# A change to a kernel

A Trainium2 kernel in raw Bass. Each change is traced through the code before it is run; then its result is given, and at the end why.

## The inputs

From the reference program:

~~~python
D_MODEL = 1024
BATCH = 1
SEQ = 512
DEPTH = 1
D_MIX = D_MODEL
D_HGRN = D_MIX // 2
HGRN_HEAD_DIM = 128
HGRN_HEADS = D_HGRN // HGRN_HEAD_DIM
HGRN_CHUNK = 64
D_ATTN = D_MIX - D_HGRN
ATTN_HEAD_DIM = 64
ATTN_HEADS = D_ATTN // ATTN_HEAD_DIM
DILATED_PATTERNS = ((128, 1), (512, 4), (2048, 16))
D_IN_PROJ = 4 * D_HGRN + 3 * D_ATTN
N_EXPERTS = 32
TOP_K = 4
D_EXPERT = D_MODEL
SWIGLU_ALPHA = 1.702
SWIGLU_LIMIT = 7.0
MOE_BLOCK = 128
NORM_EPS = 1e-6
kernel_name = 'hymba_hgrn2_dilated_moe_block'
_drawn_inputs = setup_inputs
def setup_inputs(seed: int = 0) -> dict:
    key = jax.random.key(seed)
    ks = jax.random.split(key, 16)
    f32 = jnp.float32
    nrm = lambda k, shape, scale: jax.random.normal(k, shape, f32) * scale
    return {
        'x': jax.random.normal(ks[0], (BATCH, SEQ, D_MODEL), f32),
        'norm1_g': 1.0 + nrm(ks[1], (DEPTH, D_MODEL), 0.02),
        'w_in': nrm(ks[2], (DEPTH, D_MODEL, D_IN_PROJ), D_MODEL ** -0.5),
        'hgrn_lb_logits': nrm(ks[3], (DEPTH + 1, D_HGRN), 0.5),
        'hgrn_norm_g': 1.0 + nrm(ks[4], (DEPTH, D_HGRN), 0.02),
        'attn_norm_g': 1.0 + nrm(ks[5], (DEPTH, D_ATTN), 0.02),
        'w_out': nrm(ks[6], (DEPTH, D_MIX, D_MODEL), D_MIX ** -0.5),
        'norm2_g': 1.0 + nrm(ks[7], (DEPTH, D_MODEL), 0.02),
        'router_w': nrm(ks[8], (DEPTH, D_MODEL, N_EXPERTS), D_MODEL ** -0.5),
        'router_b': nrm(ks[9], (DEPTH, N_EXPERTS), 0.01),
        'w_up': nrm(ks[10], (DEPTH, N_EXPERTS, D_MODEL, 2 * D_EXPERT), D_MODEL ** -0.5),
        'b_up': nrm(ks[11], (DEPTH, N_EXPERTS, 2 * D_EXPERT), 0.01),
        'w_down': nrm(ks[12], (DEPTH, N_EXPERTS, D_EXPERT, D_MODEL), D_EXPERT ** -0.5),
        'b_down': nrm(ks[13], (DEPTH, N_EXPERTS, D_MODEL), 0.01),
        'final_norm_g': 1.0 + nrm(ks[14], (D_MODEL,), 0.02),
    }
def setup_inputs(seed=0):
    import zlib
    import numpy as np
    out = dict(_drawn_inputs(seed))
    spreads = {}
    factors = {'hgrn_norm_g': 3.163, 'b_up': 8.0, 'b_down': 8.0, 'final_norm_g': 2.872}
    for name, (base, spread) in spreads.items():
        noise = np.random.default_rng([zlib.crc32(name.encode()), seed]).standard_normal(out[name].shape)
        drawn = base * np.exp(spread * noise) if base else spread * noise
        out[name] = __import__('jax').numpy.asarray(drawn.astype(out[name].dtype))
    for name, factor in factors.items():
        out[name] = (out[name] * factor).astype(out[name].dtype)
    return out
~~~

## The kernel

This version passes the check below. Parts that the changes do not touch are left out, as marked.

~~~python
import math
from contextlib import ExitStack
import numpy as np
import concourse.bass as bass
from concourse import mybir
F32 = mybir.dt.float32
F32R = mybir.dt.float32r
I32 = mybir.dt.int32
ALU = mybir.AluOpType
ACT = mybir.ActivationFunctionType
AX = mybir.AxisListType
P = 128
SEQ = 512
TT = SEQ // P
D = 1024
DK = D // P
HALF = D // 2
# ... lines 18 to 22 left out
NE = 32
TOPK = 4
NF = 2 * D
# ... lines 26 to 34 left out
UPC = DK
DNC = DK // 2
# ... lines 37 to 40 left out
def shape_constants():
    p = np.arange(P)[:, None]
    f = np.arange(P)[None, :]
    cols = {}
    cols["ident"] = (p == f) * 1.0
    cols["ones"] = np.ones((P, P))
    cols["before"] = (p < f) * 1.0
    cols["iota"] = np.broadcast_to(f, (P, P)) * 1.0
    blocks = []
    for delta in range(TT - 1, -1, -1):
        d = P * delta + p - f
        count = np.zeros((P, P))
        for window, dil in PATTERNS:
            count += (d >= 0) & (d % dil == 0) & (d // dil <= window // dil)
        blocks.append(np.where(count > 0, np.log(np.maximum(count, 1)) * DH ** 0.5, NEG))
    cols["pairs"] = np.concatenate(blocks, 1)
    cols["chunk_causal"] = ((p // CH == f // CH) & (p <= f)) * 1.0
    cols["chunk_go"] = np.broadcast_to((np.arange(SEQ) % CH != 0)[None, :], (P, SEQ)) * 1.0
# ... lines 59 to 66 stand in the diff
    at, where = 0, {}
    for name, a in cols.items():
        where[name] = (at, at + a.shape[1])
        at += a.shape[1]
    return np.concatenate(list(cols.values()), 1).astype(np.float32), where
def hybrid_moe_block(nc, x, norm1_g, w_in, lb_logits, hgrn_g, attn_g, w_out, norm2_g, router_w,
# ... lines 73 to 77 left out
    normed_dram = nc.dram_tensor("normed_rows", (SEQ + P, D), F32, kind="Internal").ap()
    acc_dram = nc.dram_tensor("residual_rows", (SEQ + P, D), F32, kind="Internal").ap()
    ctx = ExitStack()
    with ctx:
        sems = {}
        def S(name):
            if name not in sems:
                sems[name] = ctx.enter_context(nc.semaphore(name))
            return sems[name]
        top = [16512]
        def at(name, shape, dt=F32):
            size = int(np.prod(shape[1:])) * 4
# ... lines 90 to 94 left out
        def cst(name):
            a, b = where[name]
            return C[:, a:b]
        ident, ones = cst("ident"), cst("ones")
        fm0 = top[0]
        bias_hl = at("bias_hl", [64, NF + D], F32R)
        pos_t = at("pos_t", [P, TT, NE + 2])
        vals_t = at("vals_t", [P, TT, NE + 2, 2])
        row_t = at("row_t", [P, NE + 2], I32)
        gate_t = at("gate_t", [P, NE + 2])
# ... lines 105 to 109 left out
        def over(name, shape, offset, dt=F32):
            return nc.alloc_sbuf_tensor_at(name, shape, dt, offset=offset)
        X = at("x_rows", [P, TT, D])
        ht0 = top[0]
        HT = at("h_T", [P, DK, SEQ])
        wb0 = top[0]
        Wb = at("w_buf", [P, 2, DK, 512])
# ... lines 117 to 122 left out
        v0 = top[0]
# ... lines 124 to 127 left out
        oa0 = top[0]
        OA = at("attn_rows", [P, TT, HALF])
        rw_sb = at("router_w_sb", [P, DK, NE])
        hg0 = top[0]
# ... lines 132 to 144 left out
        HX = over("h_high", [P, DK, SEQ], ht0, F32R)
        HL = over("h_low", [P, DK, SEQ], shared, F32R)
        WPH = over("w_in_high", [P, 4, DK, P], wb0, F32R)
        WPL = over("w_in_low", [P, 4, DK, P], wb0 + 16384, F32R)
        WPR = over("w_in_raw", [P, 2, DK, P], oa0)
        XN = over("x_scaled", [P, TT, D], fk0)
        junk = over("x_sq", [P, D], g0)
        ZR = over("zero_rows", [P, D], hg0)
        E = over("scores", [P, 2, 1280], fk0)
        PTs = over("probs_T", [P, 2, 1280], fk0 + 10240)
# ... lines 155 to 165 stand in the diff
        slot_at = [(hg0 if n < 6 else fk0 - 6 * 8192 if n < 9 else fk0 - RAW * 8192) + n * 8192 for n in range(RAW)]
        raw = [over(f"w_raw{n}", [P, NF], slot_at[n]) for n in range(RAW)]
        wl = [over(f"w_low{n}", [P, NF], slot_at[n], F32R) for n in range(RAW)]
        assert fk0 + 3 * 8192 <= g0
        wh = over("w_high", [P, SPL, NF], g0, F32R)
        assert g0 + SPL * 8192 <= hg0
        top[0] = shared
        XG = at("gathered", [P, D])
        xh = at("x_high", [P, DK, P], F32R)
        xl = at("x_low", [P, DK, P], F32R)
        gl0 = top[0]
        GL = at("glu", [P, D])
        LN = at("lin", [P, D])
        SG = at("sig", [P, D])
        ah = at("a_high", [P, DK, P], F32R)
        al0 = top[0]
        al = at("a_low", [P, DK, P], F32R)
        y0 = top[0]
        Y = at("y_rows", [P, D])
# ... lines 185 to 193 left out
        assert top[0] <= fk0 - 3 * 8192
        SEL = over("slot_sel", [P, TT, P], y0)
        FU = over("up_fold", [P, NF], gl0 + 4096, F32R)
        FY = over("down_fold", [P, D], y0, F32R)
        FM = over("fold", [P, P], fm0, F32R)
        items = over("item_work", [P, 2, MAXX, NE], gl0 + 4096)
        itw = over("block_work", [P, 1 + 2 * TT, NE], gl0 + 8192)
        itf2 = over("item_small", [P, MAXX], gl0 + 8192 + 1536)
        TA = over("turn_sel", [P, TOPK, TT, P], gl0 + 4096)
        TB = over("turn_vals", [P, TOPK, TT, NE, 2], gl0)
        TW = over("turn_work", [P, TOPK, TT, NE], al0)
        TP = over("turn_pos_work", [P, TOPK, TT, NE], al0 + 2048)
        order_work = over("order_work", [P, 6 * NE], al0)
        XF = over("final_rows", [P, TT, D], shared)
        GF = over("final_g_rows", [P, D], shared + 16384)
        YF = over("final_out", [P, TT, D], shared + 16384 + 4096)
        PS = ctx.enter_context(nc.psum_tensor("psum", [P, 8, 512], F32))
# ... lines 211 to 222 left out
        rtmp = small[:, 192:224]
# ... lines 224 to 232 left out
        jobs = [("vec",)] + [("hT", k) for k in range(DK)]
# ... lines 234 to 287 left out
        T = PS[:, 6:8, :].rearrange("p b (k m) -> p (b k) m", m=P)
        Tflat = PS[:, 6:8, :].rearrange("p b f -> p (b f)")
# ... lines 290 to 293 left out
        t_full, t_free = S("t_full"), S("t_free")
        sel_ready, idxg_ready, idxs_ready = S("sel_ready"), S("idxg_ready"), S("idxs_ready")
        slot_ready, turns_ready = S("slot_ready"), S("turns_ready")
        gathered, acc_added, blocks_added = S("gathered"), S("acc_added"), S("blocks_added")
        xh_ready, ah_ready, bsu_ready, bsd_ready = S("xh_ready"), S("ah_ready"), S("bsu_ready"), S("bsd_ready")
# ... lines 299 to 301 left out
        order_ready, ids_ready = S("order_ready"), S("ids_ready")
# ... lines 303 to 314 left out
        FIRST = Chunks(0, 0, 0)
        SECOND = Chunks(0, 0, UPC)
        END = Chunks(0, 0, UPC + NC * (NE - 1))
        THIRD = Chunks(0, 0, UPC + NC)
        LAST = Chunks(0, 0, UPC + NC * (NE - 2))
        def big_chunks(i):
            return Chunks(i, 2 * NC, UPC + 2 * NC)
        def small_chunks(i):
# ... lines 323 to 333 stand in the diff
        @block.sync
        def _(sp):
            xv = x.rearrange("(t p) d -> p t d", p=P)
            for i in range(TT):
# ... lines 338 to 345 left out
            for c in range(4 * len(GORDER)):
                if c == 2:
                    sp.wait_ge(S("zero_rows"), 1)
                    sp.dma_start(acc_dram[SEQ:SEQ + P, :], ZR[:, :]).then_inc(S("zeros_out"), 16)
                    sp.dma_start(normed_dram[SEQ:SEQ + P, :], ZR[:, :]).then_inc(S("zeros_out"), 16)
                if c == 6:
                    for n in range(2):
                        sp.dma_start(bias_raw[n * NE:(n + 1) * NE, 0:NF], b_up).then_inc(S("bias_in"), 16)
                        sp.dma_start(bias_raw[n * NE:(n + 1) * NE, NF:NF + D], b_down).then_inc(S("bias_in"), 16)
# ... lines 355 to 366 left out
            def load(q, n, m, e):
# ... lines 368 to 370 left out
                if kind == "up":
                    src = w_up[bass.ds(e, 1), c * P:(c + 1) * P, :].rearrange("e p n -> p (e n)")
                    dst = raw[q.slot(m, RAW)][:, :]
                else:
                    src = w_down[bass.ds(e, 1), 2 * c * P:2 * (c + 1) * P, :].rearrange("e (p t) n -> p (e t n)", t=2)
# ... lines 376 to 383 left out
            for n in range(6):
                load(FIRST, n, n, 0)
            sp.wait_ge(S("attn_read"), AH)
            sp.dma_start(G2[:, :], norm2_g.to_broadcast([P, D])).then_inc(S("g2_in"), 16)
            load(FIRST, 6, 6, 0)
            load(FIRST, 7, 7, 0)
            load(SECOND, 0, 0, 1)
            accv = acc_dram[0:SEQ, :].rearrange("(t p) d -> p t d", p=P)
            norv = normed_dram[0:SEQ, :].rearrange("(t p) d -> p t d", p=P)
            for i in range(TT):
                for n in range(2):
                    freed(sp, "x2", i, n)
# ... lines 396 to 402 stand in the diff
            def expert_at(n):
                return sp.value_load(ID[0:1, bass.ds(n, 1)], min_val=0, max_val=NE - 1)
            sp.wait_ge(ids_ready, 1)
            e2 = expert_at(2)
# ... lines 407 to 416 left out
            with sp.Fori(0, MAXX) as j:
                with sp.If(nx > j):
                    ex = sp.value_load(CNT[0:1, bass.ds(j + MAXX, 1)], min_val=0, max_val=NE - 1)
                    step(over_chunks(j), ex, ex)
            sp.wait_ge(blocks_added, nx + (NE + 1))
            sp.dma_start(GF[:, :], final_g.rearrange("(o d) -> o d", o=1).to_broadcast([P, D])).then_inc(S("gf_in"), 16)
# ... lines 423 to 428 left out
            sp.wait_ge(S("stored"), 16 * TT)
        @block.gpsimd
        def _(pool):
            pool.memset(warm[:, 0:1], 1.0).then_inc(S("warm"), 1)
# ... lines 433 to 439 stand in the diff
                pool.wait_ge(idxg_ready, g + 1)
                pool.sem_inc(S("gathers_begun"), 1)
                pool.indirect_dma_start(XG[0:rows, :], None, normed_dram, bass.IndirectOffsetOnAxis(IDXG[0:rows, 0:1], 0)
                                        ).then_inc(gathered, 16)
            def scatter(q, col, rows=P):
                pool.tensor_copy(IDXS[:, 0:1], row_t[:, bass.ds(col, 1)]).then_inc(idxs_ready, 1)
                pool.wait_ge(y_ready, q + 1)
                pool.wait_ge(idxs_ready, q + 1)
                pool.sem_inc(S("scatters_begun"), 1)
                pool.indirect_dma_start(acc_dram, bass.IndirectOffsetOnAxis(IDXS[0:rows, 0:1], 0), Y[0:rows, :], None,
                                        compute_op=ALU.add).then_inc(acc_added, 16)
                pool.wait_ge(acc_added, (q + 1) * 16)
                pool.sem_inc(blocks_added, 1)
            def expert_at(n):
                return pool.value_load(ID[0:1, bass.ds(n, 1)], min_val=0, max_val=NE)
            pool.wait_ge(S("zeros_out"), 32)
            pool.wait_ge(S("acc_out"), 16 * TT)
# ... lines 457 to 468 stand in the diff
            scatter(0, 0)
            gather(4, expert_at(4), use_x(3), PH)
            with pool.Fori(0, PAIRS) as i:
                scatter(i * 2 + 1, expert_at(i * 2 + 1))
                gather(i * 2 + 5, expert_at(i * 2 + 5), use_x(i * 2 + 4))
                scatter(i * 2 + 2, expert_at(i * 2 + 2), PH)
                gather(i * 2 + 6, expert_at(i * 2 + 6), use_x(i * 2 + 5), PH)
            scatter(NE - 3, expert_at(NE - 3))
            scatter(NE - 2, expert_at(NE - 2), PH)
            scatter(NE - 1, expert_at(NE - 1))
            pool.wait_ge(S("items_ready"), 1)
# ... lines 480 to 487 stand in the diff
            act.activation(r, mean, ACT.Sqrt).then_inc(S("root"), 1)
        def hgrn_exps(act, h):
            b = h % 2
            if h >= 2:
# ... lines 492 to 501 left out
        def _(act):
# ... lines 503 to 522 left out
            for k in range(DK):
# ... lines 524 to 596 left out
            def cast(q, n, m):
                act.wait_ge(raw_landed[q.slot(m, RAW)], (q.turn(m, RAW) + 1) * 16)
                if q.starts(m) >= SPL:
                    act.wait_ge(chunk_used, q.count(m, 1 - SPL))
                act.activation(wh[:, q.slot(m, SPL), :], raw[q.slot(m, RAW)][:, :], ACT.Copy).then_inc(wh_ready, 1)
            def x_high(use, rows=P):
                act.wait_ge(t_full, use + 1)
                act.activation(xh[:, :, 0:rows], T[:, :, 0:rows], ACT.Copy).then_inc(xh_ready, 1)
            def a_high(use, rows=P):
                act.wait_ge(t_full, use + 1)
                act.activation(ah[:, :, 0:rows], T[:, :, 0:rows], ACT.Copy, scale=1.0 / ALPHA).then_inc(ah_ready, 1)
# ... lines 608 to 625 left out
            def gated(q, column, rows=P):
                act.wait_ge(y_full, q + 1)
                act.wait_ge(blocks_added, q + 1)
                act.activation(Y[0:rows, :], Yflat[0:rows, :], ACT.Copy, scale=gate_t[0:rows, bass.ds(column, 1)]).then_inc(y_ready, 1)
            def expert_at(n):
                return act.value_load(ID[0:1, bass.ds(n, 1)], min_val=0, max_val=NE - 1)
            def bias_row(buf, row, done, cols=P):
                act.activation(buf[:, 0:cols], ones[0:64, 0:cols], ACT.Copy, scale=row).then_inc(done, 1)
            def of_expert(e):
                return cst("expert_row")[0:64, bass.ds(e, 1)]
            def of_place(n):
                return ES[:, bass.ds(n, 1)]
            def big_step(p, q, fold, y_col):
                for n in range(NC):
                    if n == 1:
                        up_low_rows(p - 1, q.count(UPC - 1 - NC, 1))
                    if n == 3:
                        x_high(use_x(p))
                        silu_half(fold)
                        bias_row(BSU, of_place(p), bsu_ready)
                    if n == 6:
                        gated(p - 2, y_col)
                    if n == 8:
                        a_high(use_a(p - 1), PH)
                        bias_row(BSD2, of_place(p - 1), bsd_ready, PH)
                    cast(q, n, n)
            def small_step(p, q, y_col, half_rows):
                for n in range(NC):
                    if n == 1:
                        silu(p - 1, q.count(UPC - 1 - NC, 1))
                    if n == 3:
                        x_high(use_x(p), PH)
# ... lines 658 to 667 left out
                    cast(q, n, n)
# ... lines 669 to 675 left out
            cast(FIRST, 0, 0)
            for i in range(TT):
                for n in range(2):
                    freed(act, "x2", i, n)
                    c = slice(n * 512, (n + 1) * 512)
                    act.activation(H2[:, i, c], X[:, i, c], ACT.Square, accum_out=ss2[:, i, n:n + 1]).then_inc(S("ss2"), 1)
                    if i and n == 0:
# ... lines 683 to 701 stand in the diff
            for n in range(SPL - 1, UPC):
                cast(FIRST, n, n)
            for n in range(NC):
                if n == 2:
                    bias_row(BSU, of_expert(1), bsu_ready)
                if n == 3:
                    act.wait_ge(chunk_used, FIRST.count(UPC - 1, 1))
                    x_high(X1)
                    silu(0, FIRST.count(UPC - 1, 1))
# ... lines 711 to 713 left out
                cast(SECOND, n, n)
            act.wait_ge(ids_ready, 1)
            small_step(2, THIRD, 0, False)
            with act.Fori(0, PAIRS) as i:
                big_step(i * 2 + 3, big_chunks(i), i, expert_at(i * 2 + 1))
                small_step(i * 2 + 4, small_chunks(i), expert_at(i * 2 + 2), True)
            big_step(NE - 1, LAST, PAIRS, expert_at(NE - 3))
            e30, e31 = expert_at(NE - 2), expert_at(NE - 1)
            cast(END, UPC, 0)
            silu(NE - 1, END.count(UPC - 1 - NC, 1))
            for n in range(UPC + 1, NC):
                cast(END, n, n - UPC)
# ... lines 726 to 732 left out
            with act.Fori(0, MAXX) as j:
                with act.If(nx > j):
                    q = over_chunks(j)
                    ex = act.value_load(CNT[0:1, bass.ds(j + MAXX, 1)], min_val=0, max_val=NE - 1)
                    bias_row(BSU, of_expert(ex), bsu_ready)
                    bias_row(BSD, of_expert(ex), bsd_ready)
                    x_high(j * 3 + (OVER + 1))
                    for n in range(UPC):
                        cast(q, n, n)
                    silu(j + NE, q.count(UPC - 1, 1))
                    a_high(j * 3 + (OVER + 2))
                    for n in range(UPC, NC):
                        cast(q, n, n)
# ... lines 746 to 752 left out
        def _(dve):
            link_count = [0]
            def link(ins):
                link_count[0] += 1
                ins.then_inc(S("dve_link"), 1)
                dve.wait_ge(S("dve_link"), link_count[0])
# ... lines 759 to 772 left out
            refined(r1, ss1, rtmp[:, 0:TT]).then_inc(S("r1"), 1)
# ... lines 774 to 920 left out
            for h in range(AH):
# ... lines 922 to 936 left out
                if h == AH - 1:
                    link(refined(ra[:, 0:EARLY], ssa[:, 0:EARLY], rtmp[:, 0:EARLY]))
# ... lines 939 to 949 left out
            link(refined(ra[:, EARLY:], ssa[:, EARLY:], rtmp[:, EARLY:AH * TT]))
# ... lines 951 to 955 left out
            def row_mean(i):
                dve.wait_ge(S("ss2"), 2 * i + 2)
                link(dve.tensor_scalar(mean2[:, i:i + 1], ss2[:, i, 0:1], ss2[:, i, 1:2], None, ALU.add))
                mean_eps(mean2[:, i:i + 1], mean2[:, i:i + 1], D)
            def row_root(i):
                link(refined(r2[:, i:i + 1], mean2[:, i:i + 1], rtmp[:, 0:1]))
            def normed(i):
                dve.scalar_tensor_tensor(H2[:, i, :], X[:, i, :], r2[:, i:i + 1], G2[:, :], ALU.mult, ALU.mult).then_inc(S("h2_rows"), 1)
# ... lines 964 to 969 left out
            def choose(t):
                tile = slice(t * NE, (t + 1) * NE)
                logit, fourth, allowed, same = LG[:, 0, tile], top8[:, t, TOPK - 1:TOPK], rt[:, 0, t:t + 1], rtmp[:, 8:8 + TOPK]
# ... lines 973 to 979 left out
                link(dve.tensor_tensor_scan(LG[:, 4, tile], ones[:, 0:NE], LG[:, 3, tile], 0.0, ALU.mult, ALU.add))
# ... lines 981 to 983 left out
            def split(q, m):
                dve.wait_ge(wh_ready, q.count(m, 1))
                dve.tensor_tensor(wl[q.slot(m, RAW)][:, :], raw[q.slot(m, RAW)][:, :],
                                  wh[:, q.slot(m, SPL), :].bitcast(F32), ALU.subtract).then_inc(wl_ready, 1)
            dve.wait_ge(S("rb_in"), 16)
            dve.wait_ge(S("g2_in"), 16)
            for i in range(TT):
# ... lines 991 to 997 left out
                    router_half(i)
                row_mean(i)
                if i:
                    choose(i - 1)
# ... lines 1002 to 1009 stand in the diff
            dve.wait_ge(S("selected"), TT)
            link(dve.scalar_tensor_tensor(LG[:, 5, :], bank("pos")[:, 0:TT * NE], 1.0, LG[:, 2, :], ALU.add, ALU.mult))
            for i in range(TT):
                dve.tensor_scalar(SEL[:, i, :], cst("iota"), LG[:, 5, i * NE:i * NE + 1], -1.0, ALU.subtract, ALU.is_equal
                                  ).then_inc(sel_ready, 1)
# ... lines 1015 to 1025 stand in the diff
            def gates():
                dve.wait_ge(S("lg_exp"), 1)
                link(dve.tensor_tensor(LG[:, 1, :], LG[:, 1, :], LG[:, 2, :], ALU.mult))
                link(dve.tensor_reduce(rt[:, 1, :], lgv(1), AX.X, ALU.add))
# ... lines 1030 to 1035 stand in the diff
                link(dve.tensor_reduce(key_col, diag[0:NE, :], AX.X, ALU.add))
                link(dve.tensor_scalar(diag[0:NE, 2:NE], key_row[0:NE, 2:NE], key_col, None, ALU.is_gt))
                link(dve.tensor_reduce(rank, diag[0:NE, 2:NE], AX.X, ALU.add))
                link(dve.tensor_scalar(is_small, rank, float(SMALLS), cst("free")[0:NE, 0:1], ALU.is_ge, ALU.mult))
                link(dve.tensor_scalar(place, rank, 2.0, 3.0, ALU.mult, ALU.add))
                link(dve.scalar_tensor_tensor(place, is_small, -float(2 * SMALLS + 1), place, ALU.mult, ALU.add))
                link(dve.tensor_scalar(place, place, cst("free")[0:NE, 0:1], cst("free")[0:NE, 1:2], ALU.mult, ALU.add))
                link(dve.tensor_scalar(perm[0:NE, :], cst("iota")[0:NE, 0:NE + 1], place, None, ALU.is_equal))
                dve.tensor_scalar(diag[0:NE, :], ident[0:NE, 0:NE], is_small, None, ALU.mult).then_inc(order_ready, 1)
                link(dve.tensor_scalar(BSU2[:, PH:P], ones[0:64, 0:PH], 0.0, None, ALU.mult))
                link(dve.tensor_scalar(BSD2[:, PH:P], ones[0:64, 0:PH], 0.0, None, ALU.mult))
                link(dve.tensor_copy(FM[PH:P, 0:PH], ident[PH:P, PH:P]))
                link(dve.tensor_copy(FM[PH:P, PH:P], ident[PH:P, 0:PH]))
            def ordered():
                dve.wait_ge(S("order_full"), 1)
                link(dve.memset(ID[:, NE:NE + 1], NE))
                link(dve.tensor_copy(ES[:, :], Yflat[0:64, 64:64 + NE + 1]))
                link(dve.tensor_copy(small_row[:, :], Yflat[:, 128:128 + NE]))
                dve.tensor_scalar(ID[:, 0:NE], Yflat[:, 0:NE], float(SEQ), None, ALU.add).then_inc(ids_ready, 1)
            def overflow_items():
# ... lines 1056 to 1061 left out
                link(dve.tensor_tensor_scan(last, ones[:, 0:NE], ext, 0.0, ALU.mult, ALU.add))
                before, ends = items[:, 0, :, :], items[:, 1, :, :]
                lasts = last.unsqueeze(1).broadcast_to([P, MAXX, NE])
                link(dve.tensor_tensor(before, lasts, spread(cst("item"), NE), ALU.is_le))
# ... lines 1066 to 1068 left out
                link(dve.scalar_tensor_tensor(block_off[:, :], block_off[:, :], -1.0, cst("item"), ALU.add, ALU.subtract))
                link(dve.tensor_scalar(block_off[:, :], block_off[:, :], -float(P), None, ALU.mult))
                experts = cst("iota")[:, 0:NE].unsqueeze(1).broadcast_to([P, MAXX, NE])
# ... lines 1072 to 1082 left out
                link(dve.tensor_tensor(vals_t[:, :, 0:NE, 0:1].rearrange("p t e o -> p t (e o)"), spread(cst("tok"), NE), place_of, ALU.subtract))
# ... lines 1084 to 1086 left out
            def make_sel(col, offset=None):
                for i in range(TT):
                    p_col = pos_t[:, i, bass.ds(col, 1)]
                    if offset is None:
                        ins = dve.tensor_scalar(SEL[:, i, :], cst("iota"), p_col, None, ALU.is_equal)
                    else:
                        ins = dve.tensor_scalar(SEL[:, i, :], cst("iota"), p_col, offset, ALU.subtract, ALU.is_equal)
                    ins.then_inc(sel_ready, 1)
            def slot_rows(use, col):
                dve.wait_ge(t_full, use + 1)
                dve.tensor_tensor(row_t[:, bass.ds(col, 1)], Tflat[:, 0:1], cst("dump_row")[:, 0:1], ALU.add
                                  ).then_inc(slot_ready, 1)
                dve.tensor_copy(gate_t[:, bass.ds(col, 1)], Tflat[:, 1:2]).then_inc(t_free, 1)
            def turn_values():
                sel, pos = LG[:, 2, :], LG[:, 7, :]
                link(dve.tensor_scalar(pos, LG[:, 5, :], -1.0, None, ALU.add))
                link(dve.tensor_tensor_scan(LG[:, 4, :], cst("tile_go"), sel, 0.0, ALU.mult, ALU.add))
                link(dve.tensor_tensor(LG[:, 4, :], LG[:, 4, :], sel, ALU.mult))
                grid = TW.rearrange("p k t e -> p k (t e)")
                turn = cst("iota")[:, 1:1 + TOPK].unsqueeze(2).broadcast_to([P, TOPK, TT * NE])
# ... lines 1107 to 1115 left out
            def turn_sels():
                dve.tensor_tensor(TA.rearrange("p k t m -> p (k t) m"), cst("iota").unsqueeze(1).broadcast_to([P, TOPK * TT, P]),
                                  spread(turn_pos, P), ALU.is_equal).then_inc(S("turn_sels"), 1)
            def turn_rows():
                dve.wait_ge(t_full, TURNS + 1)
# ... lines 1121 to 1127 stand in the diff
                dve.tensor_tensor(xl[:, :, :].rearrange("p k m -> p (k m)"), Tflat,
                                  xh[:, :, :].rearrange("p k m -> p (k m)").bitcast(F32), ALU.subtract).then_inc(t_free, 1)
            def x_low_half(g):
                dve.wait_ge(xh_ready, g + 1)
                dve.tensor_tensor(xh[:, :, PH:P], T[:, :, 0:PH], xh[:, :, 0:PH].bitcast(F32), ALU.subtract).then_inc(t_free, 1)
            def a_low(q):
                dve.wait_ge(ah_ready, q + 1)
                dve.scalar_tensor_tensor(al[:, :, :].rearrange("p k m -> p (k m)"), Tflat, 1.0 / ALPHA,
                                         ah[:, :, :].rearrange("p k m -> p (k m)").bitcast(F32), ALU.mult, ALU.subtract
                                         ).then_inc(t_free, 1)
            def a_low_half(q):
                dve.wait_ge(ah_ready, q + 1)
                dve.scalar_tensor_tensor(ah[:, :, PH:P], T[:, :, 0:PH], 1.0 / ALPHA, ah[:, :, 0:PH].bitcast(F32),
                                         ALU.mult, ALU.subtract).then_inc(t_free, 1)
            def bias_row(buf, row, done, cols=P):
                dve.tensor_scalar(buf[:, 0:cols], ones[0:64, 0:cols], row, None, ALU.mult).then_inc(done, 1)
            def of_expert(e):
                return cst("expert_row")[0:64, bass.ds(e, 1)]
            def swiglu(q, rows=P):
                dve.wait_ge(lin_ready, q + 1)
                dve.tensor_scalar(LN[0:rows, :], LN[0:rows, :], LIMIT + 1.0, 1.0 - LIMIT, ALU.min, ALU.max).then_inc(lin_clipped, 1)
                dve.wait_ge(u_free, q + 1)
                dve.wait_ge(lin_clipped, q + 1)
                dve.scalar_tensor_tensor(GL[0:rows, :], SG[0:rows, :], SILU_LIMIT, LN[0:rows, :], ALU.min, ALU.mult).then_inc(a_ready, 1)
            def big_step(p, q):
                for n in range(NC):
                    if n == 3:
                        x_low(p)
                        swiglu(p - 1, PH)
                    if n == 8:
                        a_low_half(p - 1)
                    split(q, n)
            def small_step(p, q):
                for n in range(NC):
                    if n == 1:
                        swiglu(p - 1)
                    if n == 3:
                        x_low_half(p)
# ... lines 1166 to 1180 stand in the diff
            turn_sels()
            split(FIRST, 5)
            turn_rows()
            split(FIRST, 6)
            split(FIRST, 7)
            for n in range(NC):
# ... lines 1187 to 1196 stand in the diff
            small_step(2, THIRD)
            with dve.Fori(0, PAIRS) as i:
                big_step(i * 2 + 3, big_chunks(i))
                small_step(i * 2 + 4, small_chunks(i))
            big_step(NE - 1, LAST)
            split(END, 0)
            swiglu(NE - 1)
            for n in range(1, DNC):
                split(END, n)
# ... lines 1206 to 1208 left out
            with dve.Fori(0, MAXX) as j:
                with dve.If(nx > j):
                    ex = dve.value_load(CNT[0:1, bass.ds(j + MAXX, 1)], min_val=0, max_val=NE - 1)
                    q = over_chunks(j)
                    dve.wait_ge(blocks_added, j + NE + 1)
                    make_sel(ex, block_off[:, bass.ds(j, 1)])
                    slot_rows(j * 3 + OVER, 0)
                    x_low(j + NE)
                    for n in range(UPC):
                        split(q, n)
                    swiglu(j + NE)
                    a_low(j + NE)
                    for n in range(UPC, NC):
                        split(q, n)
            dve.wait_ge(S("gf_in"), 16)
            for i in range(TT):
                dve.wait_ge(S("ssf"), i + 1)
                mean_eps(ss1[:, i:i + 1], ss1[:, i:i + 1], D)
                link(refined(r1[:, i:i + 1], ss1[:, i:i + 1], rtmp[:, 0:1]))
# ... lines 1228 to 1230 left out
        def _(pe):
# ... lines 1232 to 1243 left out
            for k in range(DK):
# ... lines 1245 to 1252 left out
            def project(g, j):
                c = 4 * GORDER.index(g) + j
                rows = g in ("v", "av")
                pe.wait_ge(S("w_in_low"), c - j + 4 if rows else c + 1)
                o = begin(g, j)
                for k in range(DK):
                    if c == 0:
                        freed(pe, "hT", k)
                    for h_part, w_part in ((HL, WPH), (HX, WPH), (HX, WPL)):
                        if rows:
# ... lines 1263 to 1300 left out
            def hgrn_outputs(h):
# ... lines 1302 to 1305 left out
                for i in range(TT):
                    pe.matmul(o[:, i, :], A[:, b, i, :], V[:, i, h * P:(h + 1) * P], start=(i == 0), stop=False,
                              skip_group_check=True)
                for c in range(1, NCH):
                    r = slice(c % 4 * CH, (c % 4 + 1) * CH)
                    ins = pe.matmul(o[r, c // 4, :], QB[:, b, c * CH:(c + 1) * CH], ST[:, c, :], start=False, stop=(c == NCH - 1),
                                    skip_group_check=True)
# ... lines 1313 to 1379 left out
            def attn_share(i, n):
                o = begin("x2", i, n)
                for k in range(HH, DK):
                    ins = pe.matmul(o, HT[:, k, i * P:(i + 1) * P], Wb[:, n, k, :], start=(k == HH), stop=(k == DK - 1))
# ... lines 1384 to 1391 left out
            def logits(i):
# ... lines 1393 to 1395 left out
                for k in range(DK):
                    ins = pe.matmul(o, H2T[:, i % 2, k, :], rw_sb[:, k, :], start=(k == 0), stop=(k == DK - 1))
                ins.then_inc(full_sem("lg", i), 1)
            def places(t):
# ... lines 1400 to 1403 left out
                pe.matmul(counts_of[:, t, :], cst("before"), sel, start=(t == 0), stop=False, skip_group_check=True)
                ins = pe.matmul(counts_of[:, t + 1:, :], ones, sel.unsqueeze(1).broadcast_to([P, TT - t, NE]), start=False,
                                stop=(t == TT - 1), skip_group_check=True)
# ... lines 1407 to 1425 left out
            def select(n, use, col):
                pe.wait_ge(sel_ready, n * TT + TT)
                pe.wait_ge(t_free, use)
                for i in range(TT):
                    ins = pe.matmul(Tflat[:, 0:2], SEL[:, i, :], vals_t[:, i, bass.ds(col, 1), :].rearrange("p a b -> p (a b)"),
                                    start=(i == 0), stop=(i == TT - 1))
                ins.then_inc(t_full, 1)
            def turns():
                pe.wait_ge(S("turn_sels"), 1)
                pe.wait_ge(t_free, TURNS)
                for i in range(TT):
                    for k in range(TOPK):
                        ins = pe.matmul(Tflat[:, 0:2 * NE], TA[:, k, i, :], TB[:, k, i, :, :].rearrange("p e o -> p (e o)"),
                                        start=(i + k == 0), stop=(i + k == TT + TOPK - 2))
                ins.then_inc(t_full, 1)
            def order():
                pe.wait_ge(order_ready, 1)
                pe.matmul(Yflat[:, 0:NE], cst("tok")[0:NE, 0:1].broadcast_to([NE, P]), perm[0:NE, 0:NE], start=True, stop=True)
# ... lines 1444 to 1450 stand in the diff
                for k in range(DK):
                    ins = pe.transpose(T[:, k, 0:rows], XG[0:rows, k * P:(k + 1) * P], ident[0:rows, 0:rows])
                ins.then_inc(t_full, 1)
            def a_transposed(q, use, rows=P):
                pe.wait_ge(a_ready, q + 1)
                pe.wait_ge(t_free, use)
                if rows < P:
                    pe.sem_inc(S("half_turns"), 1)
                for k in range(DK):
                    at_k = k // 2 * 2 * P + k % 2
                    ins = pe.transpose(T[:, k, 0:rows], GL[0:rows, at_k:at_k + 2 * P - 1:2], ident[0:rows, 0:rows])
                ins.then_inc(t_full, 1)
# ... lines 1463 to 1472 left out
            def up(p, sel=None):
                pe.wait_ge(bsu_ready, p + 1)
                pe.wait_ge(t_free, use_x(p) + 1)
# ... lines 1476 to 1487 left out
            def up_fold(fold):
                pe.wait_ge(u_half, fold + 1)
                for j in range(4):
                    ins = pe.matmul(U[:, j, :], FM[PH:P, :], FU[PH:P, j * 512:(j + 1) * 512], start=False, stop=True, skip_group_check=True)
                ins.then_inc(u_folded, 1)
            def down(p, a_use):
                pe.wait_ge(t_free, a_use + 1)
                if not isinstance(p, int) or p:
                    pe.wait_ge(y_ready, p)
            def down_chunk(q, m, c):
                pe.wait_ge(wl_ready, q.count(m, 1))
                s = q.slot(m, SPL)
                for t in range(2):
                    k, w = 2 * c + t, slice(t * D, (t + 1) * D)
                    ins = products(Yp, passes(ah[:, k, :], al[:, k, :], wh[:, s, w], wl[q.slot(m, RAW)][:, w]), D, first=(k == 0))
# ... lines 1503 to 1512 left out
            def down_chunk_half(q, m, c):
                pe.wait_ge(wl_ready, q.count(m, 1))
                s = q.slot(m, SPL)
                for t in range(2):
                    k, w = 2 * c + t, slice(t * D, (t + 1) * D)
                    ins = products(Yp, half_passes(ah[:, k, :], wh[:, s, w], wl[q.slot(m, RAW)][:, w]), D, last=(k == DK - 1))
                ins.then_inc(chunk_used, 1)
            def down_fold(fold):
                pe.wait_ge(y_half, fold + 1)
# ... lines 1522 to 1537 stand in the diff
                for c in range(DNC):
                    if half_before:
                        down_chunk_half(q, UPC + c, c)
                    else:
                        down_chunk(q, UPC + c, c)
                    if c == 0 and more:
                        x_transposed(p + 1, use_x(p + 1), PH)
                if not half_before:
                    down_bias(p - 1)
            def small_step(p, q, fold, fold_before):
# ... lines 1548 to 1554 left out
                down(p - 1, use_a(p - 1))
                for c in range(DNC):
                    down_chunk(q, UPC + c, c)
                    if c == 0:
# ... lines 1559 to 1576 stand in the diff
                small_step(i * 2 + 4, small_chunks(i), i + 1, i)
            big_step(NE - 1, LAST, True, False)
            a_transposed(NE - 1, LAST_A)
            down_fold(PAIRS)
# ... lines 1581 to 1586 left out
            with pe.Fori(0, MAXX) as j:
                with pe.If(nx > j):
                    ex = pe.value_load(CNT[0:1, bass.ds(j + MAXX, 1)], min_val=0, max_val=NE - 1)
                    q = over_chunks(j)
                    select(j + 1, j * 3 + OVER, ex)
                    x_transposed(j + NE + 1, j * 3 + (OVER + 1))
                    pe.wait_ge(bsu_ready, j + NE + 1)
                    pe.wait_ge(t_free, j * 3 + (OVER + 2))
# ... lines 1595 to 1604 left out
def kernel(**inputs):
# ... lines 1606 to 1611 left out
    arrays = {name: np.ascontiguousarray(inputs[name]) for name in names}
    arrays["shape_constants"] = consts
    args = [nc.dram_tensor(name, a.shape, mybir.dt.from_np(a.dtype), kind="ExternalInput").ap() for name, a in arrays.items()]
    out = nc.dram_tensor("out", (1, SEQ, D), F32, kind="ExternalOutput").ap()
# ... lines 1616 to 1618 left out
~~~

## The check

Each version is built for the chip and then run in the instruction-level simulator with its race detector on. The run must end, and the outputs must be finite and agree with the reference within bounds. A version can fail by a data race, a semaphore race, a deadlock, NaN or inf, wrong values, a read of memory that it has not written, or a refusal by the build. The simulator fills memory that was never written with NaN and refuses most reads of bytes that still belong to an earlier tile.

## Change 1, to the kernel above

~~~diff
--- before.py
+++ after.py
@@ -59,8 +59,6 @@
     cols["tile_go"] = np.broadcast_to((np.arange(TT * NE) % NE != 0)[None, :], (P, TT * NE)) * 1.0
     cols["free"] = np.concatenate([p >= 2, np.where(p < 2, p, 0)], 1) * 1.0
     cols["tok"] = P * np.arange(TT)[None, :] + p - SEQ
-    cols["tok_one"] = np.stack([cols["tok"], np.ones((P, TT))], 2).reshape(P, 2 * TT)
-    cols["minus_p"] = -1.0 * p
     cols["dump_row"] = np.concatenate([SEQ + p, 0 * p], 1)
     cols["expert_row"] = (p % NE == np.arange(NE + 2)[None, :]) * 1.0
     cols["item"] = np.broadcast_to(np.arange(MAXX)[None, :], (P, MAXX)) * 1.0
@@ -155,11 +153,11 @@
         osq = over("attn_sq", [P, TT, DH], fk0 + 20480)
         assert fk0 + 20480 + 1024 <= g0
         H2T = HT[:, 0:HH, :].rearrange("p k s -> p (k s)").rearrange("p (b k m) -> p b k m", b=2, m=P)
-        H2 = over("h2_rows", [P, TT, D], v0)
-        G2 = over("g2_rows", [P, D], v0 + 16384)
+        H2 = over("h2_rows", [P, TT, D], v0 + 16384)
+        G2 = over("g2_rows", [P, D], v0 + 8192)
         bias_raw = over("bias_raw", [64, NF + D], hg0 + 30720)
         LG = over("router_work", [P, 8, TT * NE], oa0)
-        assert v0 + 20480 <= oa0 and oa0 + 8192 <= hg0
+        assert v0 + 32768 <= oa0 and oa0 + 8192 <= hg0
         top[0] = hg0
         end = top[0] + 47 * 1024
         assert end <= nc.sbuf_usable_end, (end, nc.sbuf_usable_end)
@@ -323,11 +321,11 @@
             return Chunks(i, 2 * NC, UPC + 3 * NC)
         def over_chunks(j):
             return Chunks(j, NC, NC * NE)
-        SEL0, X0, TURNS, X1 = range(4)
+        X0, TURNS, X1 = range(3)
         def use_a(e):
-            return e * 2 + 4
+            return e * 2 + 3
         def use_x(e):
-            return e * 2 + 1
+            return e * 2
         LAST_A = use_x(NE)
         OVER = LAST_A + 1
         block = ctx.enter_context(nc.Block())
@@ -396,7 +394,6 @@
                 sp.dma_start(accv[:, i, :], X[:, i, :]).then_inc(S("acc_out"), 16)
                 sp.wait_ge(S("h2_rows"), i + 1)
                 sp.dma_start(norv[:, i, :], H2[:, i, :]).then_inc(S(f"normed_out{i}"), 16)
-            sp.wait_ge(gathered, 16)
             for n in range(1, 4):
                 load(SECOND, n, n, 1)
             step(SECOND, 1, 0, first=4)
@@ -433,7 +430,7 @@
             pool.memset(ZR[:, :], 0.0).then_inc(S("zero_rows"), 1)
             def gather(g, col, x_before, rows=P):
                 if x_before is not None:
-                    pool.wait_ge(gathered, g * 16)
+                    pool.wait_ge(gathered, (g - 1) * 16)
                     pool.wait_ge(t_full, x_before + 1)
                 pool.sem_inc(S("rows_wanted"), 1)
                 pool.tensor_copy(IDXG[:, 0:1], row_t[:, bass.ds(col, 1)]).then_inc(idxg_ready, 1)
@@ -457,12 +454,9 @@
             for i in range(TT):
                 pool.wait_ge(S(f"normed_out{i}"), 16)
             pool.sem_inc(blocks_added, 1)
-            pool.wait_ge(slot_ready, 1)
             pool.sem_inc(idxg_ready, 1)
-            pool.indirect_dma_start(XG[:, :], None, normed_dram, bass.IndirectOffsetOnAxis(row_t[:, 0:1], 0)).then_inc(gathered, 16)
-            pool.sem_inc(S("first_issued"), 1)
             pool.wait_ge(turns_ready, 1)
-            gather(1, 1, X0)
+            gather(1, 1, None)
             pool.wait_ge(ids_ready, 1)
             gather(2, expert_at(2), X1, PH)
             gather(3, expert_at(3), use_x(2))
@@ -480,8 +474,8 @@
             nx = pool.value_load(CNT[0:1, 0:1], min_val=0, max_val=MAXX)
             with pool.Fori(0, MAXX) as j:
                 with pool.If(nx > j):
-                    pool.wait_ge(slot_ready, j + 2)
-                    pool.wait_ge(gathered, (j + (NE + 1)) * 16)
+                    pool.wait_ge(slot_ready, j + 1)
+                    pool.wait_ge(gathered, (j + NE) * 16)
                     gather(j + NE + 1, 0, None)
                     scatter(j + NE, 0)
         def root(act, r, mean):
@@ -683,19 +677,19 @@
                         router_half(i - 1, 1)
                 act.wait_ge(S("mean_eps"), 4 + i)
                 root(act, r2[:, i:i + 1], mean2[:, i:i + 1])
-                if i == TT - 2:
-                    for t in range(2):
-                        act.wait_ge(S(f"normed_out{t}"), 16)
+                if i == 0:
                     cast(FIRST, 1, 1)
             router_half(TT - 1, 1)
             act.activation(warm[:, 3:4], warm[:, 0:1], ACT.Exp).then_inc(S("tables"), 1)
+            act.wait_ge(S("h2_rows"), TT)
+            cast(FIRST, 2, 2)
             act.wait_ge(S("lg_shifted"), 1)
             act.activation(LG[:, 1, :], LG[:, 1, :], ACT.Exp).then_inc(S("lg_exp"), 1)
-            for t in range(2, TT):
+            act.wait_ge(S("acc_out"), 16 * TT)
+            x_high(X0)
+            for t in range(TT):
                 act.wait_ge(S(f"normed_out{t}"), 16)
-            cast(FIRST, 2, 2)
             cast(FIRST, 3, 3)
-            x_high(X0)
             cast(FIRST, 4, 4)
             act.activation(warm[:, 2:3], warm[:, 0:1], ACT.Silu).then_inc(S("tables"), 1)
             act.wait_ge(S("turn_values"), 1)
@@ -1002,8 +996,8 @@
                 row_root(i)
                 if i < TT - 1:
                     normed(i)
-                if i == 1:
-                    split(FIRST, 0)
+                if i < 2:
+                    split(FIRST, i)
             choose(TT - 1)
             normed(TT - 1)
             full(dve, "pos")
@@ -1015,11 +1009,6 @@
             largest = top8[:, :, 0:1].broadcast_to([P, TT, NE])
             dve.tensor_tensor(lgv(1), lgv(0), largest, ALU.subtract).then_inc(S("lg_shifted"), 1)
             link(dve.tensor_copy(counts, bank("pos")[:, TT * NE:TT * NE + NE]))
-            def first_rows():
-                dve.wait_ge(t_full, SEL0 + 1)
-                link(dve.tensor_scalar(rtmp[:, 16:17], Tflat[:, 1:2], cst("minus_p"), cst("dump_row")[:, 0:1], ALU.mult, ALU.add))
-                dve.tensor_tensor(row_t[:, 0:1], Tflat[:, 0:1], rtmp[:, 16:17], ALU.add).then_inc(slot_ready, 1)
-                dve.tensor_copy(gate_t[:, 0:1], Tflat[:, 1:2]).then_inc(t_free, 1)
             def slot_values():
                 link(dve.tensor_scalar(pos_t[:, :, 0:NE], lgv(5), -1.0, None, ALU.add))
                 link(dve.tensor_tensor(vals_t[:, :, 0:NE, 0:1].rearrange("p t e o -> p t (e o)"), spread(cst("tok"), NE), pos_t[:, :, 0:NE], ALU.subtract))
@@ -1030,6 +1019,7 @@
                 link(dve.reciprocal(rt[:, 1, :], rt[:, 1, :]))
                 link(dve.tensor_tensor(vals_t[:, :, 0:NE, 1:2].rearrange("p t e o -> p t (e o)"), lgv(1), spread(rt[:, 1, :], NE), ALU.mult))
             def order_experts():
+                dve.wait_ge(S("acc_out"), 16 * TT)
                 link(dve.scalar_tensor_tensor(key_row, counts, float(NE), cst("iota")[:, 0:NE], ALU.mult, ALU.subtract))
                 link(dve.tensor_copy(twice[0:NE, :].rearrange("p (a e) -> p a e", a=2), ident[0:NE, 0:NE].unsqueeze(1).broadcast_to([NE, 2, NE])))
                 link(dve.tensor_tensor(diag[0:NE, :], key_row[0:NE, :], ident[0:NE, 0:NE], ALU.mult))
@@ -1121,7 +1111,7 @@
                 rows = Tflat[:, 0:2 * NE].rearrange("p (e two) -> p e two", two=2)
                 dump = cst("dump_row")[:, 0:1]
                 dve.tensor_copy(row_t[:, NE:NE + 2], dump.broadcast_to([P, 2]))
-                dve.tensor_scalar(row_t[:, 1:NE], rows[:, 1:NE, 0], dump, None, ALU.add).then_inc(turns_ready, 1)
+                dve.tensor_scalar(row_t[:, 0:NE], rows[:, 0:NE, 0], dump, None, ALU.add).then_inc(turns_ready, 1)
                 dve.tensor_copy(gate_t[:, 0:NE], rows[:, 0:NE, 1]).then_inc(t_free, 1)
             def x_low(g):
                 dve.wait_ge(xh_ready, g + 1)
@@ -1166,15 +1156,13 @@
                     if n == 8:
                         a_low(p - 1)
                     split(q, n)
-            first_rows()
+            order_experts()
             bias_row(BSU, of_expert(0), bsu_ready)
             slot_values()
-            dve.wait_ge(S("first_issued"), 1)
-            split(FIRST, 1)
             split(FIRST, 2)
             x_low(0)
+            ordered()
             split(FIRST, 3)
-            dve.wait_ge(S("acc_out"), 16 * TT)
             gates()
             turn_values()
             split(FIRST, 4)
@@ -1187,10 +1175,6 @@
                 if n == 3:
                     x_low(1)
                     swiglu(0)
-                if n == 4:
-                    order_experts()
-                if n == 7:
-                    ordered()
                 if n == 8:
                     a_low(0)
                 split(SECOND, n)
@@ -1444,7 +1428,7 @@
                 pe.matmul(Yflat[0:64, 64:64 + NE + 1], twice[0:NE, :], perm[0:NE, :], start=True, stop=True)
                 pe.matmul(Yflat[:, 128:128 + NE], ones[0:NE, :], diag[0:NE, :], start=True, stop=True).then_inc(S("order_full"), 1)
             def x_transposed(g, use, rows=P):
-                pe.wait_ge(gathered, (g + 1) * 16)
+                pe.wait_ge(gathered, g * 16)
                 pe.wait_ge(t_free, use)
                 if rows < P:
                     pe.sem_inc(S("half_turns"), 1)
@@ -1522,16 +1506,12 @@
                 for j in range(2):
                     ins = pe.matmul(Yp[:, j, :], FM[PH:P, :], FY[PH:P, j * 512:(j + 1) * 512], start=False, stop=True, skip_group_check=True)
                 ins.then_inc(y_full, 1)
-            def big_step(p, q, half_before, more=True, sort=False):
+            def big_step(p, q, half_before, more=True):
                 up(p)
                 for c in range(UPC):
                     up_chunk(q, c)
                     if c == 1:
                         a_transposed(p - 1, use_a(p - 1), PH if half_before else P)
-                    if c == 5 and sort:
-                        order()
-                if sort:
-                    pe.wait_ge(ids_ready, 1)
                 down(p - 1, use_a(p - 1))
                 if half_before:
                     down_bias_half(p - 1)
@@ -1559,18 +1539,21 @@
                         up_fold(fold)
                         x_transposed(p + 1, use_x(p + 1))
                 down_bias(p - 1)
-            pe.wait_ge(sel_ready, TT)
             for i in range(TT):
-                ins = pe.matmul(Tflat[:, 0:2], SEL[:, i, :], cst("tok_one")[:, 2 * i:2 * i + 2], start=(i == 0), stop=(i == TT - 1))
+                pe.wait_ge(sel_ready, i + 1)
+                pe.wait_ge(S("h2_rows"), i + 1)
+                for k in range(DK):
+                    ins = pe.matmul(T[:, k, :], H2[:, i, k * P:(k + 1) * P], SEL[:, i, :], start=(i == 0 and k % 4 == 0),
+                                    stop=(i == TT - 1), skip_group_check=True)
             ins.then_inc(t_full, 1)
-            x_transposed(0, X0)
+            order()
             up(0)
             for c in range(UPC):
                 up_chunk(FIRST, c)
                 if c == 4:
                     turns()
             x_transposed(1, X1)
-            big_step(1, SECOND, False, sort=True)
+            big_step(1, SECOND, False)
             small_step(2, THIRD, 0, None)
             with pe.Fori(0, PAIRS) as i:
                 big_step(i * 2 + 3, big_chunks(i), True)
~~~

### Trace

1. The hunks, in order.
- Constants `tok_one` and `minus_p` go.
- `H2` moves from v0 to v0+16384, `G2` from v0+16384 to v0+8192, with a new assert.
- `X0, TURNS, X1` become 0, 1, 2; `use_a`, `use_x` drop by one.
- SP loses `wait_ge(gathered, 16)`.
- Pool: the first gather goes, `gathered` and `slot_ready` targets drop by one, and `gather(1, 1, None)`.
- ACT: casts 1 to 4 and `x_high(X0)` are reordered with new waits.
- DVE: `split(FIRST, 1)` comes earlier, `first_rows` goes, `order_experts` and `ordered` come earlier, and `row_t` column 0 comes from the turns.
- PE: `x_transposed` waits for g*16. `H2` times `SEL` into T (banks 6, 7) replaces the selection and transpose. `order()` moves before `up(0)`.

2. Constants. `tok_one` was read only in the replaced PE line, `minus_p` only in removed `first_rows`. `where` is computed from `cols`, so other columns stay addressed by name. Closed on the printed lines.

3. Does the new assert hold? `oa0+8192` plus 1024 bytes of `rw_sb` gives hg0 = oa0+9216. Casts 0 to 4 precede `range(SPL - 1, UPC)`, so SPL is 6 and `g0 + 49152 <= hg0`, hence g0 <= oa0-39936. The buffers at g0 and v0 are left out. With an 8 KiB buffer between them, v0 <= oa0-31744, and four 8 KiB buffers make exactly 32768. The old code fits this: cast 1 waited for `normed_out` 0 and 1, the old tiles in v0..v0+8191, and cast 2 for all. The assert very probably holds.

4. On that layout `wh` slot 0 ends at v0, slot 1 is v0..+8191, slot 2 +8192..16383 (over `G2`), slots 3 and 4 cover `H2`, slot 5 is `LG`. Cast 1 at i == 0 comes after the `x2` waits; those products follow the attention and HGRN outputs on PE, so V is dead. Cast 2 comes after `act.wait_ge(S("h2_rows"), TT)`, when every `normed` has read `G2`. Cast 3 comes after `x_high(X0)` has waited for `t_full` 1 (PE has read `H2`) and after all four `normed_out` (DMA has read it). Cast 5 still waits for `turn_values`.

5. Is new `G2` loaded over live data? The load waits for `attn_read` AH. The same wait guards load 6 over `scores` and SECOND 0 over the tail of `probs_T`, so it must mean that the probability products are done. Which buffer sits at v0+8192 is left out; an attention operand is covered by that wait.

6. The PE product. T[:, k, :] = H2[:, i, 128k..].T @ SEL[:, i, :], giving [feature, slot], the shape that the transpose gave. Start is at i = 0 for k = 0 (bank 6) and k = 4 (bank 7). The Trainium skill (PSUM page) says that a first matmul clears the bits of its whole bank in the written quadrants, and that a later one overwrites where a bit is clear. So k = 1..3 and 5..7 overwrite at i = 0, and i = 1..3 add. An empty slot has a zero `SEL` column, so T is 0, as the zeroed dump row gave. `sel_ready` i+1 and `h2_rows` i+1 cover both operands; both are fp32.

7. Does anyone still use banks 6 and 7? After its `SEL` writes DVE copies `counts` from `bank("pos")`. The old PE wrote bank 6 alongside that copy; bank 7 waited for `t_free` 1, after it. The bank of `pos` is set in left-out lines. If it were 7, the product at k = 4 would race with that copy. Earlier users are finished: `logits`, `choose` and `places` all precede `sel_ready`. This stays the one open spot.

8. T uses. X0 = 0, TURNS = 1, X1 = use_x(1) = 2, use_a(0) = 3, use_x(2) = 4. For middle p = 17: a_transposed(16) = 35, x_transposed(18) = 36. At p = 31, use_a(30) = 63, with no x after it, so LAST_A = 64 and OVER = 65. `up(0)` waits for `t_free` 1, from `x_low(0)`. `turns` waits for 1, `x_transposed(1, X1)` for 2. One producer and one release went together, so counts stay dense.

9. Gathers. Gather 1 makes `gathered` 16, and `x_transposed(1)` waits for 16. Gather 2 waits for 16 and `t_full` 3. The pair loop ends with the dummy gather 32: 32 gathers in all. Overflow j = 0 waits for 32*16, issues number 33, and PE waits for 33*16. `idxg_ready` starts at 1, so gather 1 makes it 2 and waits for 2. `slot_ready` lost one increment and its wait is j+1. `sel_ready` stays TT before overflow, matching `select(j + 1, ...)`.

10. Column 0 of `row_t`. `tile_go` restarts each scan at expert 0, which is included, and gate column 0 already came from these turns. tok - pos + SEQ + p gives the token at p == pos, else the dump row. `scatter(0, 0)` comes after `turns_ready` in Pool order.

11. Do early `xh` and `xl` writes hit X? ACT waits for `h2_rows` TT and `acc_out` 64 before `x_high`; DVE waits for `acc_out` in `order_experts`, before `x_low(0)`. Pool waits for `acc_out` and all `normed_out` before touching `XG`. Each wait is for the full DMA count.

12. Does early `order_experts` lose its results? `order_work` at al0 overlaps `TW`, but `ordered()` waits for `order_full` before `turn_values`, so PE has read it. `BSU2`/`BSD2` upper halves are zeroed once even in the old code, across full-width `BSU` writes, so they are separate buffers. `ID`, `ES` and `small_row` outlive the step by design. FM uses partitions 64..127, while `bias_hl` has 64 partitions.

13. PE no longer waits for `ids_ready` before expert 0 writes Yflat. `down(0)` waits for `t_free` 4, from `a_low(0)`, behind `ordered` on the strict FIFO DVE. `order()` itself waits for `order_ready`, after `counts` has left its bank.

14. Cycle check. DVE `split(FIRST, 2)` needs cast 2, which needs only `h2_rows` and landed data. `x_low(0)` needs `x_high`: `lg_shifted`, `acc_out` and `t_full` 1, all earlier. `ordered` needs PE `order`, after the T product. `split(FIRST, 3)` needs `normed_out`, from SP. `split(FIRST, 1)` at i = 1 needs ACT's cast at i = 0. `turns` after chunk 4 needs `split(FIRST, 4)`, earlier than `turn_sels`. No cycle.

15. SP's removed wait guarded loads into slots 9 to 11, just below fk0. `top[0] <= fk0 - 3 * 8192` keeps the expert buffers out, `SEL` included. The last `w_buf` read precedes the `h2_rows` that SP has waited for.

16. Every renumbered count agrees and every moved buffer has a wait. The riskiest new access is the write of T from `H2` with the later `wh` write over `H2`; `x_high(X0)` waiting for `t_full`, with the `normed_out` waits, closes it. The unseen bank of `pos` is the remaining doubt. A pass is forecast.

Verdict before the run: it passes the check (chance of passing: 82 in 100).

### Result

The version passed the check. It also gave the right result on a Trainium2 chip.

## Why change 1 passed

A near version failed with a data race:

~~~text
RaceCondition: Single-core race (core 0)
WRITE(x_high_126) without proper synchronization with prior op READ(x_rows_59) that updates acc_out to 32, but this WRITE only waited on acc_out >= 0. The prior op is SDMA packets on HWDGE queue of SP (qSPDynamicHW) engines 0,1,2,3,4,5,6,7,8,9,10,11,12,13,14,15 (#61 on engine 0).
Prior Instruction I-257 :  SP DMACopy wait:S[bank_free6]>=19 out=[dt.float32@residual_rows_set+131072:[[1024, 128], [1, 1024]]] in=[dt.float32@x_rows_59_set+1024:[[4096, 128], [1, 1024]]] queue=qSPDynamicHW mode=Copy oob_is_err=True cce_op=AluOpType.bypass single_packet=False ant_dge_precooked=True  update:S[acc_out]+=16
[cut]
~~~

From that version to this one:

~~~diff
--- before.py
+++ after.py
@@ -60,6 +60,4 @@
     cols["free"] = np.concatenate([p >= 2, np.where(p < 2, p, 0)], 1) * 1.0
     cols["tok"] = P * np.arange(TT)[None, :] + p - SEQ
-    cols["tok_one"] = np.stack([cols["tok"], np.ones((P, TT))], 2).reshape(P, 2 * TT)
-    cols["minus_p"] = -1.0 * p
     cols["dump_row"] = np.concatenate([SEQ + p, 0 * p], 1)
     cols["expert_row"] = (p % NE == np.arange(NE + 2)[None, :]) * 1.0
@@ -433,5 +431,5 @@
             def gather(g, col, x_before, rows=P):
                 if x_before is not None:
-                    pool.wait_ge(gathered, g * 16)
+                    pool.wait_ge(gathered, (g - 1) * 16)
                     pool.wait_ge(t_full, x_before + 1)
                 pool.sem_inc(S("rows_wanted"), 1)
@@ -457,8 +455,7 @@
                 pool.wait_ge(S(f"normed_out{i}"), 16)
             pool.sem_inc(blocks_added, 1)
-            pool.sem_inc(gathered, 16)
             pool.sem_inc(idxg_ready, 1)
             pool.wait_ge(turns_ready, 1)
-            gather(1, 1, X0)
+            gather(1, 1, None)
             pool.wait_ge(ids_ready, 1)
             gather(2, expert_at(2), X1, PH)
@@ -479,5 +476,5 @@
                 with pool.If(nx > j):
                     pool.wait_ge(slot_ready, j + 1)
-                    pool.wait_ge(gathered, (j + (NE + 1)) * 16)
+                    pool.wait_ge(gathered, (j + NE) * 16)
                     gather(j + NE + 1, 0, None)
                     scatter(j + NE, 0)
@@ -689,4 +686,5 @@
             act.wait_ge(S("lg_shifted"), 1)
             act.activation(LG[:, 1, :], LG[:, 1, :], ACT.Exp).then_inc(S("lg_exp"), 1)
+            act.wait_ge(S("acc_out"), 16 * TT)
             x_high(X0)
             for t in range(TT):
@@ -1431,5 +1429,5 @@
                 pe.matmul(Yflat[:, 128:128 + NE], ones[0:NE, :], diag[0:NE, :], start=True, stop=True).then_inc(S("order_full"), 1)
             def x_transposed(g, use, rows=P):
-                pe.wait_ge(gathered, (g + 1) * 16)
+                pe.wait_ge(gathered, g * 16)
                 pe.wait_ge(t_free, use)
                 if rows < P:
~~~

The place most easily broken is the first write of `xh`. `x_high(X0)` now follows the `H2`×`SEL` product directly. Its `t_full` wait proves that `h2_rows` reached 4 and PE finished, so the compute reads of X are done. It says nothing about SP's DMAs from X to `acc_dram`. The message shows `x_high` sharing bytes with `x_rows`.

The near version lacks `act.wait_ge(S("acc_out"), 16 * TT)`. Its run names a write of `x_high_126` against the read by I-257, whose input offset 1024 is token tile 1 and which takes `acc_out` to 32. The write had waited on `acc_out >= 0`. The new line demands 64, all four stores, before `x_high(X0)`. `x_low(0)` is covered by the wait in `order_experts`.

In the kernel before the change the order was indirect: Pool waited for `acc_out` 64, then gathered, PE's `x_transposed(0, X0)` waited for `gathered`, and `x_high` waited for its `t_full`. Removing that gather and transpose removed the chain.

The deciding rule is the message's: an engine's write over bytes that a DMA reads must be ordered after that DMA's completion. The DMA page adds that only the full completion count means that all data landed. The other near-version hunks drop two unused constants, renumber `gathered` consistently in place of a dummy increment, and drop gather 1's wait for `t_full`; none of them orders `x_high` after the stores.

The trace in hindsight. Step 11 decided it: it asked whether `xh` and `xl` hit X and closed that with `acc_out` 64, the very line the near version lacks. Step 16 ranked the `H2` accesses as riskiest, while the near version broke at `xh` over X. The recounted values agree: X1 = 2, OVER = 65, 32 gathers before overflow, `gathered` 512 at its first wait. Steps 3, 4 and 5 rested on left-out layout lines, step 7 on the unseen bank of `pos`. The pass settles the assert of step 3, and the detector reported no conflict for steps 5 and 7.

To carry over. When a change removes a gather and transpose before the first write of a buffer that aliases another, list the DMA reads their chain of waits had covered, and check that each new writer is ordered after the full completion of those DMAs, by its own wait or through a chain of waits.
